# A change to a kernel

A Trainium2 kernel in Tile for eight cores. Each change is traced through the code before it is run; then its result is given, and at the end why.

## The inputs

From the reference program:

~~~python
D_MODEL = 1024
BATCH = 1
SEQ = 256
DEPTH = 1
MEM_LEN = 256
MOBA_HEADS = D_MODEL // 128
MOBA_HEAD_DIM = 64
MOBA_WIDTH = MOBA_HEADS * MOBA_HEAD_DIM
MOBA_BLOCK = 256
MOBA_TOPK = 3
MOBA_Q_CHUNK = 32
GLA_HEADS = 4
GLA_VAL_DIM = (D_MODEL // 2) // GLA_HEADS
GLA_KEY_DIM = GLA_VAL_DIM // 2
GLA_K_WIDTH = GLA_HEADS * GLA_KEY_DIM
GLA_V_WIDTH = GLA_HEADS * GLA_VAL_DIM
GLA_GATE_RANK = 16
GLA_GATE_TEMP = 16.0
GLA_CHUNK = 64
MIX_WIDTH = MOBA_WIDTH + GLA_V_WIDTH
IN_SPLITS = (MOBA_WIDTH, MOBA_WIDTH, MOBA_WIDTH, GLA_K_WIDTH, GLA_K_WIDTH, GLA_V_WIDTH, GLA_V_WIDTH, GLA_GATE_RANK)
IN_WIDTH = 3 * MOBA_WIDTH + 2 * GLA_K_WIDTH + 2 * GLA_V_WIDTH + GLA_GATE_RANK
XATTN_HEADS = 4
XATTN_HEAD_DIM = D_MODEL // XATTN_HEADS
D_FF = 4 * D_MODEL
LN_EPS = 1e-5
RMS_EPS = 1e-6
DEEPNORM_ALPHA = (2.0 * DEPTH) ** 0.25
DEEPNORM_BETA = (8.0 * DEPTH) ** -0.25
kernel_name = "hymba_moba_gla_deepnorm_layer"
_drawn_inputs = setup_float32
def setup_float32(seed: int = 0) -> dict:
    key = jax.random.key(0)
    ks = jax.random.split(key, 32)
    f32 = jnp.float32
    def nrm(k, shape, fan_in, gain=1.0):
        return jax.random.normal(k, shape, f32) * (gain * fan_in ** -0.5)
    L = DEPTH
    b = DEEPNORM_BETA
    in_gains = (1.0, 1.0, b, 1.0, 1.0, b, 1.0, 1.0)
    pieces = [nrm(ks[10 + i], (L, D_MODEL, w), D_MODEL, g) for i, (w, g) in enumerate(zip(IN_SPLITS, in_gains))]
    w_in = jnp.concatenate(pieces, axis=-1)
    xkv = jnp.concatenate([nrm(ks[20], (L, D_MODEL, D_MODEL), D_MODEL), nrm(ks[21], (L, D_MODEL, D_MODEL), D_MODEL, b)], axis=-1)
    return {
        "x": jax.random.normal(ks[0], (BATCH, SEQ, D_MODEL), f32),
        "mem": jax.random.normal(ks[1], (BATCH, MEM_LEN, D_MODEL), f32),
        "w_in": w_in,
        "w_gate_up": nrm(ks[2], (L, GLA_GATE_RANK, GLA_K_WIDTH), GLA_GATE_RANK),
        "b_gate": 0.1 * jax.random.normal(ks[3], (L, GLA_K_WIDTH), f32),
        "gla_norm_g": 1.0 + 0.02 * jax.random.normal(ks[4], (L, GLA_VAL_DIM), f32),
        "w_mix_o": nrm(ks[5], (L, MIX_WIDTH, D_MODEL), MIX_WIDTH, b),
        "ln1_g": 1.0 + 0.02 * jax.random.normal(ks[6], (L, D_MODEL), f32),
        "ln1_b": 0.02 * jax.random.normal(ks[7], (L, D_MODEL), f32),
        "w_xq": nrm(ks[8], (L, D_MODEL, D_MODEL), D_MODEL),
        "w_xkv": xkv,
        "w_xo": nrm(ks[9], (L, D_MODEL, D_MODEL), D_MODEL, b),
        "ln2_g": 1.0 + 0.02 * jax.random.normal(ks[22], (L, D_MODEL), f32),
        "ln2_b": 0.02 * jax.random.normal(ks[23], (L, D_MODEL), f32),
        "w_ff1": nrm(ks[24], (L, D_MODEL, D_FF), D_MODEL, b),
        "w_ff2": nrm(ks[25], (L, D_FF, D_MODEL), D_FF, b),
        "ln3_g": 1.0 + 0.02 * jax.random.normal(ks[26], (L, D_MODEL), f32),
        "ln3_b": 0.02 * jax.random.normal(ks[27], (L, D_MODEL), f32),
    }
def setup_float32(seed=0):
    import zlib
    import numpy as np
    out = dict(_drawn_inputs(seed))
    spreads = {}
    factors = {'w_gate_up': 2.839,
     'b_gate': 7.089,
     'gla_norm_g': 25.296,
     'ln1_g': 2.716,
     'ln1_b': 2.861,
     'ln2_g': 7.664,
     'ln2_b': 7.863,
     'ln3_g': 7.821,
     'ln3_b': 8.73}
    for name, (base, spread) in spreads.items():
        noise = np.random.default_rng([zlib.crc32(name.encode()), seed]).standard_normal(out[name].shape)
        drawn = base * np.exp(spread * noise) if base else spread * noise
        out[name] = __import__('jax').numpy.asarray(drawn.astype(out[name].dtype))
    for name, factor in factors.items():
        out[name] = (out[name] * factor).astype(out[name].dtype)
    return out
def setup_inputs():
    return {k: jnp.asarray(v).astype(jnp.bfloat16) for k, v in setup_float32(0).items()}
~~~

## The kernel

This version passes the check below.

~~~python
import ml_dtypes
import numpy as np
import concourse.bass as bass
import concourse.tile as tile
from concourse import mybir
BF = mybir.dt.bfloat16
F32 = mybir.dt.float32
AF = mybir.ActivationFunctionType
OP = mybir.AluOpType
AX = mybir.AxisListType
ET = mybir.EngineType
CORES = ("core_a", "core_b", "hbm")
PAIRS = ("core_a", "core_b")
ALPHA = 2.0 ** 0.25
LN_EPS = 1e-5
RMS_EPS = 1e-6
def input_shard_spec():
    return {
        "w_gate_up": (None, None, PAIRS),
        "b_gate": (None, PAIRS),
        "w_mix_o": (None, None, CORES),
        "w_xq": (None, None, PAIRS),
        "w_xo": (None, PAIRS, None),
        "w_ff1": (None, None, CORES),
        "w_ff2": (None, CORES, None),
    }
def _consts():
    bf = ml_dtypes.bfloat16
    p = np.arange(128)
    c = np.zeros((128, 260), np.float32)
    c[:, 0:128] = (p[None, :] >= p[:, None]) & (p[None, :] // 64 == p[:, None] // 64)
    c[:, 128:256] = (p[None, :] // 64 == p[:, None] // 64) / 128.0
    c[:, 256] = 1.0 / 1024
    c[:, 259] = 1.0 / 1024
    d = np.zeros((128, 1408), np.float32)
    for g in range(4):
        for q in range(4):
            for r4 in range(4):
                d[4 * g + r4 : 128 : 16, 32 * (4 * g + q) + 2 * (4 * r4 + q)] = 1
    for r in range(16):
        for k in range(8):
            d[16 * k + r, 512 + 128 * (k % 2) + 2 * (4 * r + k // 2)] = 1
    for r in range(16):
        d[r, 768 + 8 * r : 776 + 8 * r] = 1
    for i in range(2):
        for q in range(4):
            d[4 * i + q, 896 + 128 * i + 2 * q : 1024 + 128 * i : 8] = 1
    f = np.zeros((128, 130), np.float32)
    for r in range(8):
        f[2 * r, 0] = 1
        f[2 * r + 1, 1] = 1
        d[2 * r, 1152:1280] = 1
        d[2 * r + 1, 1280:1408] = 1
    f[:, 2:130] = (p[:, None] // 8 == p[None, :] // 8) / 4.0
    al = np.zeros((8, 128, 384), np.float32)
    for h in range(8):
        slope = 2.0 ** (-8.0 * (h + 1) / 8)
        for ti, (off, n) in enumerate(((0, 128), (128, 256))):
            e = (ti * 128 + p)[:, None] - np.arange(n)[None, :]
            al[h, :, off : off + n] = np.where(e >= 0, -slope * e, -1e30)
    return c.astype(bf), d.astype(bf), f, al.astype(bf)
def kernel(tc, ins, outs):
    nc = tc.nc
    G = [list(range(8))]
    pid = nc.partition_id()
    hh = pid // 2
    half = pid % 2
    cb, cd, cf, cal = _consts()
    tcb, tcd = nc.inline_tensor(cb, name="cbf"), nc.inline_tensor(cd, name="cbf2")
    tcf, tal = nc.inline_tensor(cf, name="cf32"), nc.inline_tensor(cal, name="calibi")
    V, A, P, T, SY = nc.vector, nc.scalar, nc.gpsimd, nc.tensor, nc.sync
    L, H = slice(0, 64), slice(64, 128)
    with (
        tc.sbuf_pool(name="sb", bufs=1) as sb,
        tc.psum_pool(name="pp", bufs=7) as pp,
        tc.psum_pool(name="pf", bufs=1) as pf,
    ):
        def S(name, shape, dt=BF):
            return sb.tile(shape, dt, name=name, tag=name)
        def ps(name):
            return pp.tile([128, 512], F32, name=name, tag="ps")
        def psb(name):
            return pp.tile([128, 1024], BF, name=name, tag="ps")
        def mm(out, lhsT, rhs, start=True, stop=True):
            T.matmul(out, lhsT, rhs, start=start, stop=stop)
        mixall = S("mixall", [128, 8, 256])
        v1all = S("v1all", [128, 8, 256])
        st1all = S("st1all", [16, 256], F32)
        attall = S("attall", [128, 8, 128])
        v2all = [S("v2all%d" % a, [128, 8, 128]) for a in range(2)]
        st2all = S("st2all", [16, 256], F32)
        ffall = [S("ffall%d" % a, [128, 1024]) for a in range(2)]
        x2all = S("x2all", [128, 2, 130])
        outall = [S("outall%d" % a, [128, 8, 256]) for a in range(2)]
        FILL = S("FILL", [128, 1])
        V.memset(FILL[:], 0.0)
        C = S("C", [128, 260])
        X = S("X", [128, 2, 1024])
        WI = S("WI", [128, 8, 608])
        P.memset(WI[:, :, 592:608], 0.0)
        WG = S("WG", [128, 64])
        P.memset(WG[:], 0.0)
        I = S("I", [128, 128])
        P.memset(I[:], 1.0)
        P.affine_select(I[:], I[:], [[-1, 128]], OP.is_equal, 0.0, base=0, channel_multiplier=1)
        I = I[:]
        ASD = S("ASD", [128, 2, 128])
        ASL = S("ASL", [128, 128])
        P.memset(ASD[:], 0.0)
        CE = S("CE", [128, 4], F32)
        P.memset(CE[:, 3:4], 60.0)
        P.memset(CE[:, 2:3], float(np.log(LN_EPS)))
        P.memset(CE[:, 0:1], LN_EPS / ALPHA**2)
        P.memset(CE[:, 1:2], RMS_EPS)
        EPS, REPS, LOGEPS, SIXTY = (CE[:, i : i + 1] for i in range(4))
        fb = pf.tile([128, 512], F32, name="fb", tag="fb")
        def fill(n):
            for _ in range(n):
                mm(fb[:], FILL[:].to_broadcast([128, 128]), FILL[:].to_broadcast([128, 512]))
        def after(d, earlier):
            tc.add_manual_dep(
                d.ins,
                earlier.ins.name,
                mybir.DependencyInfo(mybir.DependencyClass.Sync, mybir.DependencyReason.DATA),
                reason="keep the rings free for the exchange",
            )
        shared = [mixall, v1all, st1all, attall, *v2all, st2all, *ffall, x2all, *outall]
        with (
            tc.manual_schedule(engines={ET.PE, ET.DVE, ET.Activation, ET.SP}),
            tc.collective(replica_groups=G, shared_outs=[t[:] for t in shared], sems=14) as cc,
        ):
            sems = list(cc.sems)
            def bcast(out, in_, **kw):
                s = sems.pop(0)
                inc = cc.remote_dma_broadcast_einops(out, in_, remote_sem=s, **kw)
                trig = cc.last_trigger
                cc.wait_inc(s, inc, acquire=[out])
                return trig
            x = ins["x"][:][0].rearrange("(t p) c -> p t c", p=128)
            w_in = ins["w_in"][:][0].rearrange("(k p) f -> p k f", p=128)
            SY.dma_start(out=X[:, 0, 0:512], in_=x[:, 0, 0:512])
            A.dma_start(out=X[:, 0, 512:1024], in_=x[:, 0, 512:1024])
            SY.dma_start(out=X[:, 1, :], in_=x[:, 1, :])
            def wi(dst, n, src, eng=SY):
                eng.dma_start(out=WI[:, :, dst : dst + n], in_=w_in[:, :, bass.ds(src, n)])
            wi(576, 16, 3072, A)
            A.preload_act_table_set("natural_log_exp_and_others")
            wi(0, 64, pid * 64)
            wi(64, 64, 512 + pid * 64)
            for g in range(4):
                A.dma_start(out=WG[32 * g : 32 * g + 16], in_=ins["w_gate_up"][:][0])
            BG = S("BG", [128, 1])
            for p in (L, H):
                A.dma_start(out=BG[p, :], in_=ins["b_gate"][:].rearrange("o f -> f o"))
            wi(128, 64, 1536 + hh * 64)
            wi(192, 64, 1792 + hh * 64)
            AL = S("AL", [128, 384])
            SY.dma_start(out=AL[:], in_=tal[bass.ds(pid, 1)].rearrange("o p f -> (o p) f"))
            wi(448, 64, 2048 + (pid + 1 - 2 * half) * 64)
            wi(512, 64, 2048 + pid * 64)
            wi(320, 64, 2560 + pid * 64)
            wi(384, 64, 1024 + pid * 64)
            SY.dma_start(out=C[:], in_=tcb[:])
            GN = S("GN", [128, 1])
            for p in (L, H):
                SY.dma_start(out=GN[p, :], in_=ins["gla_norm_g"][:][:, bass.ds(half * 64, 64)].rearrange("o f -> f o"))
            MEM = S("MEM", [128, 2, 1024])
            SY.dma_start(out=MEM[:], in_=ins["mem"][:][0].rearrange("(t p) c -> p t c", p=128))
            VR = S("VR", [32, 128])
            for i, n in enumerate(("ln1_g", "ln1_b", "ln2_g", "ln2_b")):
                SY.dma_start(out=VR[8 * i : 8 * i + 8], in_=ins[n][:].rearrange("o (k f) -> (o k) f", k=8))
            WM = S("WM", [128, 8, 128])
            wm = ins["w_mix_o"][:][0]
            SY.dma_start(out=WM[L], in_=wm[0:512].rearrange("(k p) f -> p k f", p=64))
            SY.dma_start(out=WM[H], in_=wm[512:1024].rearrange("(k p) f -> p k f", p=64))
            xkv = ins["w_xkv"][:][0].rearrange("(k p) f -> p k f", p=128)
            wq = ins["w_xq"][:][0].rearrange("(k p) f -> p k f", p=128)
            WQ = S("WQ", [128, 8, 256])
            WK = S("WK", [128, 8, 256])
            WV = S("WV", [128, 8, 256])
            SY.dma_start(out=WK[:], in_=xkv[:, :, bass.ds(hh * 256, 256)])
            F = S("F", [16, 2], F32)
            FB = S("FB", [16, 256])
            E0, E1 = C[:, 256:258], C[:, 258:260]
            TRI = C[:, 0:128].bitcast(mybir.dt.uint16).rearrange("p (u t) -> p u t", u=2)
            SEL2, SELM, SELE, SEL2B = F[:, 0:2], FB[:, 0:128], FB[:, 128:256], FB[:, 0:256:128]
            def flip(dst, src, r, g, copy):
                t = psb("flip")
                for i in range(4):
                    k = 4 * g + i
                    T.transpose(t[:, i * 128 : i * 128 + 128], src[:, r, k * 128 : k * 128 + 128], I)
                return lambda: copy(
                    dst[:, 4 * g : 4 * g + 4, r * 128 : r * 128 + 128], t[:, 0:512].rearrange("p (k r) -> p k r", k=4)
                )
            fill(5)
            XT = S("XT", [128, 8, 256])
            for r in range(2):
                for g in range(2):
                    flip(XT, X, r, g, A.copy if g > r else V.tensor_copy)()
            gp = ps("gp")
            for k in range(8):
                g = slice(32 * (k % 4), 32 * (k % 4) + 32)
                mm(gp[g, 0:256], WI[:, k, 576:608], XT[:, k, :], start=k < 4, stop=k >= 4)
            BGF = S("BGF", [128, 1], F32)
            V.tensor_copy(BGF[:], BG[:])
            GLR = S("GLR", [128, 256])
            A.copy(GLR[:], gp[:, 0:256])
            mq = ps("mq")
            def moba(ks):
                for k in ks:
                    mm(mq[:, 0:256], WI[:, k, 0:128], XT[:, k, :], start=k == 0, stop=k == 7)
            def halves(name, lo):
                t = ps(name)
                for k in range(8):
                    for b, p in enumerate((L, H)):
                        mm(t[p, 0:128], WI[:, k, lo : lo + 64], XT[:, k, 128 * b : 128 * b + 128], start=k == 0, stop=k == 7)
                return t
            moba(range(5))
            zp = ps("zp")
            mm(zp[L, 0:128], WG[:], GLR[:, 0:128])
            mm(zp[H, 0:128], WG[:], GLR[:, 128:256])
            moba(range(5, 8))
            gq = halves("gq", 128)
            gk = halves("gk", 192)
            QK = S("QK", [64, 2, 256])
            ZA = S("ZA", [128, 128], F32)
            ZM = S("ZM", [128, 128], F32)
            A.activation(ZA[:], zp[:, 0:128], AF.Abs, bias=BGF[:])
            V.tensor_scalar(ZM[:], zp[:, 0:128], BGF[:], 0.0, OP.add, OP.min)
            V.tensor_scalar(QK[:, 0], mq[L, 0:256], 0.125, None, OP.mult)
            V.tensor_copy(QK[:, 1], mq[H, 0:256])
            ZE = S("ZE", [128, 128], F32)
            A.activation(ZE[:], ZA[:], AF.Exp, scale=-1.0)
            ZL = S("ZL", [128, 128], F32)
            A.activation(ZL[:], ZE[:], AF.Ln, bias=1.0)
            B = S("B", [128, 128], F32)
            V.tensor_tensor_scan(B[:], ZM[:], ZL[:], 0.0, OP.add, OP.subtract)
            sp = ps("sp")
            mm(sp[:, 0:128], I, AL[:, 0:128], stop=False)
            mm(sp[:, 128:384], I, AL[:, 128:384], start=False, stop=False)
            mm(sp[:, 0:128], QK[:, 0, 0:128], QK[:, 1, 0:128], start=False, stop=False)
            mm(sp[:, 128:384], QK[:, 0, 128:256], QK[:, 1, :], start=False)
            D = S("D", [128, 128], F32)
            D2 = S("D2", [128, 256], F32)
            ch = lambda a: a.rearrange("p (c t) -> p c t", c=2)
            V.tensor_tensor(ch(D[:]), ch(B[:]), ch(B[:])[:, :, 31:32].to_broadcast([128, 2, 64]), OP.subtract)
            P.tensor_scalar(D2[:, 0:64], B[:, 64:128], B[:, 63:64], None, OP.subtract)
            P.tensor_scalar(D2[:, 64:128], B[:, 0:64], B[:, 63:64], -1.0, OP.subtract, OP.mult)
            P.tensor_copy(D2[H, 128:256], B[H])
            V.tensor_scalar(D[:], D[:], 1280.0, -1280.0, OP.min, OP.max)
            V.tensor_scalar(D2[L, 128:256], B[L], B[L, 127:128], -1.0, OP.subtract, OP.mult)
            EX = S("EX", [128, 2, 128], F32)
            E2 = S("E2", [128, 256], F32)
            A.activation(EX[:, 0], D[:], AF.Exp, scale=1.0 / 16)
            A.activation(EX[:, 1], D[:], AF.Exp, scale=-1.0 / 16)
            A.activation(E2[:], D2[:], AF.Exp, scale=1.0 / 16)
            NM = [S("NM%d" % i, [128, 1], F32) for i in range(2)]
            SM = [S("SM%d" % i, [128, 1], F32) for i in range(2)]
            RS = [S("RS%d" % i, [128, 1], F32) for i in range(2)]
            PE_ = [S("PE_%d" % i, [128, 128 + 128 * i]) for i in range(2)]
            PN = S("PN", [128, 384])
            parts = ((0, 128), (128, 256))
            VV = S("VV", [128, 2, 128])
            VA = S("VA", [128, 2, 64])
            for i, (o, n) in enumerate(parts):
                V.tensor_reduce(NM[i][:], sp[:, o : o + n], AX.X, OP.max, negate=True)
            def weights(i):
                o, n = parts[i]
                A.activation(PE_[i][:], sp[:, o : o + n], AF.Exp, bias=NM[i][:], accum_out=SM[i][:])
            def normed(i):
                o, n = parts[i]
                V.reciprocal(RS[i][:], SM[i][:])
                V.tensor_scalar(PN[:, o : o + n], PE_[i][:], RS[i][:], 1.0 / ALPHA, OP.mult, OP.mult)
            QD = S("QD", [128, 2, 128])
            V.scalar_tensor_tensor(QD[:, 0], gq[:, 0:128], 0.125, EX[:, 0], OP.mult, OP.mult)
            V.tensor_tensor(QD[:, 1], gk[:, 0:128], EX[:, 1], OP.mult)
            Q2 = S("Q2", [128, 2, 64])
            Q3 = S("Q3", [64, 2, 128])
            V.scalar_tensor_tensor(Q2[:, 0], gq[:, 64:128], 0.125, E2[:, 0:64], OP.mult, OP.mult)
            V.tensor_tensor(Q2[:, 1], gk[:, 0:64], E2[:, 64:128], OP.mult)
            V.scalar_tensor_tensor(Q3[:, 0], gq[H, 0:128], 0.125, E2[H, 128:256], OP.mult, OP.mult)
            V.tensor_tensor(Q3[:, 1], gk[L, 0:128], E2[L, 128:256], OP.mult)
            pr = lambda a: a.rearrange("p (i t) -> p i t", i=2)
            vg = ps("vg")
            def vgla(r):
                for k in range(8):
                    mm(vg[:, r * 128 : r * 128 + 128], XT[:, k, r * 128 : r * 128 + 128], WI[:, k, 448:576], start=k == 0, stop=k == 7)
            va = {}
            def vmoba(r):
                if r == 0:
                    va[0] = ps("va")
                for k in range(8):
                    mm(va[0][:, r * 64 : r * 64 + 64], XT[:, k, r * 128 : r * 128 + 128], WI[:, k, 384:448], start=k == 0, stop=k == 7)
            GNF = S("GNF", [128, 1], F32)
            RC = S("RC", [128, 128], F32)
            SG = S("SG", [128, 128], F32)
            rp = ps("rp")
            def gate(ks):
                for k in ks:
                    for b, p in enumerate((L, H)):
                        mm(rp[p, 0:128], WI[:, k, 320:384], XT[:, k, 128 * b : 128 * b + 128], start=k == 0, stop=k == 7)
            vgla(0)
            vgla(1)
            gate(range(8))
            ad, al = [ps("ad%d" % b) for b in range(2)], ps("al")
            for b, p in enumerate((L, H)):
                for u in range(2):
                    c = slice(64 * u, 64 * u + 64)
                    mm(ad[b][c, 0:64], QD[p, 1, c], QD[p, 0, c])
            near = [ad[b][0:64, 64:128] for b in range(2)]
            for b, p in enumerate((L, H)):
                mm(near[b], Q2[p, 1], Q2[p, 0])
            mm(al[:, 0:128], Q3[:, 1], Q3[:, 0])
            weights(0)
            weights(1)
            A.copy(VV[:], vg[:, 0:256].rearrange("p (r e) -> p r e", r=2))
            A.activation(RC[:], rp[:, 0:128], AF.Relu, bias=SIXTY)
            A.copy(ASL[:], al[:, 0:128])
            A.activation(RC[:], RC[:], AF.Exp, scale=-1.0, bias=SIXTY)
            for b in range(2):
                V.copy_predicated(
                    ASD[:, b].rearrange("p (u t) -> p u t", u=2), TRI, ad[b][:, 0:64].unsqueeze(1).to_broadcast([128, 2, 64])
                )
            for b in range(2):
                V.tensor_copy(ASD[0:64, b, 64:128], near[b])
            op_ = ps("op")
            for j in range(2):
                e, c = slice(64 - 64 * j, 128 - 64 * j), slice(128 * j, 128 * j + 128)
                mm(op_[L, c], VV[:, 0, e], ASD[:, 0])
                mm(op_[H, c], VV[:, 0, e], ASL[:], stop=False)
                mm(op_[H, c], VV[:, 1, e], ASD[:, 1], start=False)
            OSQ = S("OSQ", [128, 256])
            A.activation(OSQ[:], op_[:, 0:256], AF.Square)
            A.activation(RC[:], RC[:], AF.Ln, bias=1.0)
            V.tensor_scalar(GNF[:], GN[:], 1.0 / ALPHA, None, OP.mult)
            normed(0)
            normed(1)
            pt = psb("pt")
            for i in range(3):
                T.transpose(pt[:, i * 128 : i * 128 + 128], PN[:, i * 128 : i * 128 + 128], I)
            mp = ps("mp")
            for j in range(2):
                mm(mp[:, 0:128], C[:, 128:256], OSQ[:, 128 * j : 128 * j + 128], start=j == 0, stop=j == 1)
            va = ps("va")
            for r in range(2):
                for k in range(8):
                    mm(va[:, r * 64 : r * 64 + 64], XT[:, k, r * 128 : r * 128 + 128], WI[:, k, 384:448], start=k == 0, stop=k == 7)
            PT = S("PT", [128, 384])
            V.tensor_copy(PT[:], pt[:, 0:384])
            A.activation(RC[:], RC[:], AF.Exp, scale=-1.0)
            V.scalar_tensor_tensor(SG[:], rp[:, 0:128], GNF[:], RC[:], OP.mult, OP.mult)
            RO = S("RO", [128, 128], F32)
            V.tensor_tensor(RO[:], op_[:, 0:128], SG[:], OP.mult)
            LM = S("LM", [128, 128], F32)
            A.activation(LM[:], mp[:, 0:128], AF.Ln, bias=REPS)
            A.copy(VA[:], va[:, 0:128].rearrange("p (r e) -> p r e", r=2))
            A.activation(LM[:], LM[:], AF.Exp, scale=-0.5)
            MT = S("MT", [128, 8, 256])
            flips = [flip(MT, MEM, 0, g, V.tensor_copy) for g in range(2)]
            MIX = S("MIX", [64, 256])
            MIG = S("MIG", [128, 128])
            mo = ps("mo")
            mm(mo[L, 0:256], VA[:, 0], PT[:, 0:256], stop=False)
            mm(mo[L, 128:256], VA[:, 1], PT[:, 256:384], start=False)
            flips += [flip(MT, MEM, 1, g, A.copy) for g in range(2)]
            i_mix = V.tensor_tensor(MIG[:], RO[:], LM[:], OP.mult)
            for b, p in enumerate((L, H)):
                bcast(mixall[H, :, 128 * b : 128 * b + 128], MIG[p], repeat="R p f -> S p R f")
            A.copy(MIX[:], mo[L, 0:256])
            bcast(mixall[L], MIX[:], repeat="R p f -> S p R f")
            wv = xkv[:, :, bass.ds(1024 + hh * 256, 256)]
            after(SY.dma_start(out=WQ[:], in_=wq), i_mix)
            SY.dma_start(out=WV[:, 0:4], in_=wv[:, 0:4])
            SY.dma_start(out=F[:], in_=tcf[0:16, 0:2])
            SY.dma_start(out=FB[:], in_=tcd[0:16, 1152:1408])
            C2 = S("C2", [128, 28, 32])
            CS = S("CS", [8, 256])
            RV = S("RV", [8, 256])
            G2R = S("G2R", [128, 2, 128])
            BQ = S("BQ", [128, 128], F32)
            WO = S("WO", [128, 2, 1024])
            wo = ins["w_xo"][:][0].rearrange("(k p) f -> p k f", p=128)
            W1 = S("W1", [128, 8, 512])
            w1 = ins["w_ff1"][:][0].rearrange("(k p) f -> p k f", p=128)
            W2 = S("W2", [128, 4, 1024])
            w2 = ins["w_ff2"][:][0].rearrange("(k p) f -> p k f", p=128)
            for f in flips:
                f()
            vp_ = psb("vecs")
            T.transpose(vp_[:, 0:32], VR[:], I[0:32, 0:32])
            VC = S("VC", [128, 32])
            V.tensor_copy(VC[:], vp_[:, 0:32])
            VF = S("VF", [128, 3], F32)
            V.tensor_copy(VF[:].unsqueeze(2), VC[:, 0:24].rearrange("p (i k) -> p i k", k=8)[:, :, bass.ds(pid, 1)])
            GB1 = S("GB1", [128, 8, 2])
            GB2 = S("GB2", [128, 8, 2])
            for i, t in enumerate((GB1, GB2)):
                V.tensor_scalar(t[:, :, 0], VC[:, 16 * i : 16 * i + 8], -1.0, None, OP.mult)
                V.tensor_copy(t[:, :, 1], VC[:, 16 * i + 8 : 16 * i + 16])
            KT = S("KT", [128, 2, 256])
            VM = S("VM", [128, 2, 256])
            def keys(d):
                t = ps("kt")
                for k in range(8):
                    mm(t[:, 0:256], WK[:, k, d * 128 : d * 128 + 128], MT[:, k, :], start=k == 0, stop=k == 7)
                A.mul(KT[:, d], t[:, 0:256], 1.0 / 16)
            vm = {}
            def values(m, ks=range(8)):
                if ks[0] == 0:
                    vm[m] = ps("vm")
                for k in ks:
                    mm(vm[m][:, 0:256], MT[:, k, m * 128 : m * 128 + 128], WV[:, k, :], start=k == 0, stop=k == 7)
                if ks[-1] == 7:
                    A.copy(VM[:, m], vm[m][:, 0:256])
            keys(0)
            y1 = ps("y1")
            mm(y1[:, 0:256], I, XT[:, bass.ds(pid, 1), :].rearrange("p o r -> p (o r)"), stop=False)
            for k in range(8):
                mm(y1[:, 0:256], WM[:, k, :], mixall[:, k, :], start=False, stop=k == 7)
            V1 = S("V1", [128, 256])
            A.mul(V1[:], y1[:, 0:256], VF[:, 0:1])
            bcast(v1all[:], V1[:], repeat="R p f -> S p R f")
            def sums(name, sq, yb):
                t = ps(name + "p")
                mm(t[0:2, 0:256], E1, sq[:], stop=False)
                mm(t[0:2, 0:256], E0, yb[:], start=False)
                st = S(name, [2, 256], F32)
                return st, V.tensor_copy(st[:], t[0:2, 0:256])
            sq1, yb1 = S("sq1", [128, 256]), S("yb1", [128, 256])
            A.activation(sq1[:], y1[:, 0:256], AF.Square)
            V.tensor_copy(yb1[:], y1[:, 0:256])
            keys(1)
            gb = ps("gb")
            for d in range(2):
                for k in range(8):
                    mm(gb[:, 2 * d : 2 * d + 2], WQ[:, k, d * 128 : d * 128 + 128], GB1[:, k, :], start=k == 0, stop=k == 7)
            BQC = S("BQC", [128, 4])
            V.tensor_copy(BQC[:], gb[:, 0:4])
            st1, i_st1 = sums("st1", sq1, yb1)
            bcast(st1all[:], st1[:], repeat="R p f -> S (R p) f")
            after(SY.dma_start(out=WV[:, 4:8], in_=wv[:, 4:8]), i_st1)
            SY.dma_start(out=WO[:], in_=wo)
            SY.dma_start(out=W1[:], in_=w1)
            SY.dma_start(out=C2[:], in_=tcd[:, 0:896].rearrange("p (i m) -> p i m", i=28))
            SY.dma_start(out=CS[:], in_=tcd[0:8, 896:1152])
            for i, n in enumerate(("ln3_g", "ln3_b")):
                SY.dma_start(out=RV[4 * i : 4 * i + 4], in_=ins[n][:].rearrange("o (q f) -> (o q) f", q=4))
            for i, n in enumerate(("ln2_g", "ln2_b")):
                SY.dma_start(out=G2R[:, i, :], in_=ins[n][:][:, bass.ds(pid * 128, 128)].to_broadcast([128, 128]))
            SY.dma_start(out=BQ[:], in_=tcf[:, 2:130])
            ba = ps("ba")
            for i in range(2):
                for d in range(2):
                    lhsT = BQC[:, 2 * d + i : 2 * d + i + 1].to_broadcast([128, 128])
                    mm(ba[:, 256 * i : 256 * i + 256], lhsT, KT[:, d], start=d == 0, stop=d == 1)
            BA = S("BA", [128, 2, 256], F32)
            A.copy(BA[:], ba[:].rearrange("p (i m) -> p i m", i=2))
            mine = bass.ds(half * 128, 128)
            qp = [ps("qp%d" % d) for d in range(2)]
            QT = S("QT", [128, 2, 128])
            def query(d):
                for k in range(8):
                    mm(qp[d][:, 0:128], WQ[:, k, d * 128 : d * 128 + 128], v1all[:, k, mine], start=k == 0, stop=k == 7)
                (A.copy if d == 0 else V.tensor_copy)(QT[:, d], qp[d][:, 0:128])
            values(0, range(4))
            query(0)
            query(1)
            ST1H = S("ST1H", [16, 128], F32)
            P.tensor_copy(ST1H[:], st1all[:, mine])
            def split(st, eng):
                hi, lo = S("STH", [16, 256]), S("STL", [16, 256])
                eng.tensor_copy(hi[:], st[:])
                eng.tensor_tensor(lo[:], st[:], hi[:], OP.subtract)
                return hi, lo
            STH, STL = split(st1all, P)
            rt = ps("rs1p")
            mm(rt[:, 0:2], ST1H[:], SEL2)
            rs1 = S("rs1", [128, 4], F32)
            V.tensor_copy(rs1[:, 0:1], rt[:, 0:1])
            V.scalar_tensor_tensor(rs1[:, 2:3], rs1[:, 0:1], rs1[:, 0:1], rt[:, 1:2], OP.mult, OP.subtract, reverse1=True)
            query(1)
            A.activation(rs1[:, 2:3], rs1[:, 2:3], AF.Ln, bias=EPS)
            A.activation(rs1[:, 2:3], rs1[:, 2:3], AF.Exp, scale=-0.5)
            xs = ps("xs")
            for d in range(2):
                mm(xs[:, 0:256], QT[:, d], KT[:, d], start=d == 0, stop=d == 1)
            mbm, mbe = ps("mbm"), ps("mbe")
            values(0, range(4, 8))
            for t, sel in ((mbm, SELM), (mbe, SELE)):
                mm(t[:, 0:256], sel, STH[:], stop=False)
                mm(t[:, 0:256], sel, STL[:], start=False)
            XA = S("XA", [128, 256], F32)
            XB = S("XB", [128, 256], F32)
            XS = S("XS", [128, 256], F32)
            XW = S("XW", [128, 256], F32)
            V.scalar_tensor_tensor(XW[:], BA[:, 0], rs1[:, 0:1], xs[:, 0:256], OP.mult, OP.add)
            V.scalar_tensor_tensor(XS[:], XW[:], rs1[:, 2:3], BA[:, 1], OP.mult, OP.add)
            XM = S("XM", [128, 1], F32)
            XR = S("XR", [128, 1], F32)
            V.tensor_reduce(XM[:], XS[:], AX.X, OP.max, negate=True)
            XP = S("XP", [128, 256])
            A.activation(XP[:], XS[:], AF.Exp, bias=XM[:], accum_out=XR[:])
            values(1)
            A.copy(XA[:], mbm[:, 0:256])
            A.activation(XB[:], XA[:], AF.Square)
            V.reciprocal(XR[:], XR[:])
            V.tensor_scalar(XP[:], XP[:], XR[:], 1.0 / ALPHA, OP.mult, OP.mult)
            xpt = psb("xpt")
            for m in range(2):
                T.transpose(xpt[:, m * 128 : m * 128 + 128], XP[:, m * 128 : m * 128 + 128], I)
            fill(2)
            XPT = S("XPT", [128, 2, 128])
            V.tensor_copy(XPT[:], xpt[:, 0:256].rearrange("p (m r) -> p m r", m=2))
            V.tensor_tensor(XB[:], mbe[:, 0:256], XB[:], OP.subtract)
            xo = ps("xo")
            for d in range(2):
                for m in range(2):
                    mm(xo[:, d * 128 : d * 128 + 128], VM[:, m, d * 128 : d * 128 + 128], XPT[:, m], start=m == 0, stop=m == 1)
            fill(2)
            XO = S("XO", [128, 2, 128])
            V.tensor_copy(XO[:], xo[:, 0:256].rearrange("p (d r) -> p d r", d=2))
            V.tensor_tensor(XA[:], y1[:, 0:256], XA[:], OP.subtract)
            A.activation(XB[:], XB[:], AF.Ln, bias=EPS)
            A.activation(XB[:], XB[:], AF.Exp, scale=-0.5)
            X1 = S("X1", [128, 256])
            ATT = S("ATT", [128, 8, 128])
            for j in range(4):
                t = ps("aop")
                for i in range(2):
                    f = 2 * j + i
                    for d in range(2):
                        mm(t[:, i * 128 : i * 128 + 128], WO[:, d, f * 128 : f * 128 + 128], XO[:, d], start=d == 0, stop=d == 1)
                i_att = (V.tensor_copy if j % 2 == 0 else A.copy)(ATT[:, 2 * j : 2 * j + 2, :], t[:, 0:256].rearrange("p (i r) -> p i r", i=2))
            bcast(attall[:], ATT[:], rearrange="R p S f -> S p R f")
            after(SY.dma_start(out=W2[:, 0:2], in_=w2[:, 0:2]), i_att)
            V.tensor_tensor(XA[:], XA[:], XB[:], OP.mult)
            V.tensor_scalar(X1[:], XA[:], VF[:, 0:1], VF[:, 1:2], OP.mult, OP.add)
            gw = ps("gw")
            for f in range(4):
                for k in range(8):
                    mm(gw[:, 2 * f : 2 * f + 2], W1[:, k, f * 128 : f * 128 + 128], GB2[:, k, :], start=k == 0, stop=k == 7)
            GWC = S("GWC", [128, 8])
            A.copy(GWC[:], gw[:, 0:8])
            gwt = psb("gwt")
            for f in range(4):
                T.transpose(gwt[0:2, f * 128 : f * 128 + 128], GWC[:, 2 * f : 2 * f + 2], I)
            GW = S("GW", [2, 512])
            A.copy(GW[:], gwt[0:2, 0:512])
            y2 = [ps("y2%d" % a) for a in range(2)]
            V2 = S("V2", [128, 256])
            hs_ = [slice(0, 128), slice(128, 256)]
            for a in range(2):
                mm(y2[a][:, 0:128], I, X1[:, hs_[a]], stop=False)
            fill(1)
            for a in range(2):
                for h in range(4):
                    mm(y2[a][:, 0:128], I, attall[:, 2 * h + a, :], start=False, stop=h == 3)
            for a in range(2):
                if a == 0:
                    A.mul(V2[:, hs_[a]], y2[a][:, 0:128], VF[:, 2:3])
                else:
                    V.tensor_scalar(V2[:, hs_[a]], y2[a][:, 0:128], VF[:, 2:3], None, OP.mult)
                bcast(v2all[a][:], V2[:, hs_[a]], repeat="R p f -> S p R f")
            t = ps("rows")
            for i in range(2):
                mm(t[:, 256 * i : 256 * i + 256], CS[:, 128 * i : 128 * i + 128], RV[:])
            sq2, yb2 = S("sq2", [128, 256]), S("yb2", [128, 256])
            for a in range(2):
                A.activation(sq2[:, hs_[a]], y2[a][:, 0:128], AF.Square)
                V.tensor_copy(yb2[:, hs_[a]], y2[a][:, 0:128])
            st2, i_st2 = sums("st2", sq2, yb2)
            after(SY.dma_start(out=W2[:, 2:4], in_=w2[:, 2:4]), i_st2)
            bcast(st2all[:], st2[:], repeat="R p f -> S (R p) f")
            G2A = S("G2A", [128, 2, 128])
            V.tensor_scalar(G2A[:], G2R[:], ALPHA, None, OP.mult)
            STH, STL = split(st2all, V)
            MSR = S("MSR", [2, 256])
            u0 = ps("u0")
            u1 = [ps("u1%d" % j) for j in range(2)]
            HS = [S("HS%d" % a, [128, 4, 128]) for a in range(2)]
            def u_at(f, a):
                return u0[:, f * 128 : f * 128 + 128] if a == 0 else u1[f // 2][:, f % 2 * 128 : f % 2 * 128 + 128]
            def ff1(a, f):
                for k in range(8):
                    first = k == 0 and (f == 0 or (a == 1 and f == 2))
                    mm(u_at(f, a), W1[:, k, f * 128 : f * 128 + 128], v2all[a][:, k, :], start=first, stop=False)
            def correct(a, f):
                mm(u_at(f, a), GW[:, f * 128 : f * 128 + 128], MSR[:, hs_[a]], start=False, stop=f == 3 or (a == 1 and f == 1))
            def square(a, j):
                ur = S("ur%d%d" % (a, j), [128, 2, 128])
                src = u0[:, 256 * j : 256 * j + 256] if a == 0 else u1[j][:, 0:256]
                A.activation(ur[:], src.rearrange("p (f r) -> p f r", f=2), AF.Relu)
                V.tensor_tensor(HS[a][:, 2 * j : 2 * j + 2], ur[:], ur[:], OP.mult)
            PART = [S("PART%d" % a, [128, 1024]) for a in range(2)]
            f2 = {}
            def ff2(a, n, fs, at=0, w=256):
                if fs[0] == 0:
                    f2[a, n, at] = ps("f2")
                t = f2[a, n, at]
                cs = slice(256 * n + at, 256 * n + at + w)
                for f in fs:
                    mm(t[:, 0:w], HS[a][:, f], W2[:, f, cs], start=f == 0, stop=f == 3)
                if fs[-1] == 3:
                    (V.tensor_copy if a == 1 and (n % 2 == 0 or at) else A.copy)(PART[a][:, cs], t[:, 0:w])
            ROWS = S("ROWS", [128, 2, 256])
            A.copy(ROWS[:], t[:].rearrange("p (i f) -> p i f", i=2))
            fill(2)
            y2t = psb("y2t")
            for a in range(2):
                T.transpose(y2t[:, hs_[a]], yb2[:, hs_[a]], I)
            for f in range(3):
                ff1(0, f)
            m2 = ps("m2")
            for a in range(2):
                for t in (STH, STL):
                    mm(m2[:, 2 * a : 2 * a + 2], t[:, hs_[a]], SEL2B, start=a == 0 and t is STH, stop=a == 1 and t is STL)
            s2 = S("s2", [128, 2, 4], F32)
            sb2 = S("sb2", [128, 2, 2])
            V.tensor_copy(s2[:, :, 0:2], m2[:, 0:4].rearrange("p (a m) -> p a m", a=2))
            V.tensor_tensor(s2[:, :, 2], s2[:, :, 0], s2[:, :, 0], OP.mult)
            V.tensor_tensor(s2[:, :, 2], s2[:, :, 1], s2[:, :, 2], OP.subtract)
            V.tensor_scalar(s2[:, :, 2], s2[:, :, 2], LN_EPS / ALPHA**2, None, OP.add)
            A.activation(s2[:, :, 3], s2[:, :, 2], AF.Ln)
            A.activation(s2[:, :, 3], s2[:, :, 3], AF.Exp, scale=0.5)
            V.tensor_copy(sb2[:, :, 0], s2[:, :, 0])
            V.tensor_copy(sb2[:, :, 1], s2[:, :, 3])
            ff1(0, 3)
            ff1(1, 0)
            ff1(1, 1)
            msp = psb("msp")
            for a in range(2):
                T.transpose(msp[0:2, hs_[a]], sb2[:, a], I)
            V.tensor_copy(MSR[:], msp[0:2, 0:256])
            X2 = S("X2", [128, 2, 130])
            XC = S("XC", [128, 2, 128], F32)
            P.memset(X2[:, :, 128:129], 0.0)
            def residual_rows(a):
                V.scalar_tensor_tensor(X2[:, a, 129:130], s2[:, a, 2:3], LN_EPS, s2[:, a, 2:3], OP.mult, OP.mult)
                V.tensor_scalar(XC[:, a], y2t[:, hs_[a]], s2[:, a, 0:1], s2[:, a, 3:4], OP.subtract, OP.mult)
                V.tensor_tensor(XC[:, a], XC[:, a], G2A[:, 0], OP.mult)
                V.scalar_tensor_tensor(X2[:, a, 0:128], G2A[:, 1], s2[:, a, 2:3], XC[:, a], OP.mult, OP.add)
            residual_rows(0)
            residual_rows(1)
            bcast(x2all[:], X2[:], rearrange="R (S r) a f -> S (R r) a f")
            ff1(1, 2)
            for f in range(4):
                correct(0, f)
            square(0, 0)
            square(0, 1)
            ff1(1, 3)
            for f in range(4):
                correct(1, f)
            square(1, 0)
            square(1, 1)
            for n in range(4):
                ff2(0, n, range(4))
            bcast(ffall[0][:], PART[0][:], rearrange="R (S p) f -> S (R p) f")
            for n in range(3):
                ff2(1, n, range(4))
            ff2(1, 3, range(4), 0, 128)
            ff2(1, 3, range(4), 128, 128)
            bcast(ffall[1][:], PART[1][:], rearrange="R (S p) f -> S (R p) f")
            Y3 = [S("Y3%d" % a, [128, 256], F32) for a in range(2)]
            Z3 = [S("Z3%d" % a, [128, 256]) for a in range(2)]
            BS = [S("BS%d" % a, [128, 8], F32) for a in range(2)]
            f3 = [S("f3%d" % a, [128, 6], F32) for a in range(2)]
            C3 = C2[:].rearrange("p i m -> p (i m)")
            y3 = [ps("y3%d" % a) for a in range(2)]
            cp = [ps("cp%d" % a) for a in range(2)]
            def residual(a):
                for kk in range(2):
                    mm(
                        y3[a][:, 128 * kk : 128 * kk + 128],
                        C3[:, 512 + 128 * kk : 640 + 128 * kk],
                        x2all[:, a, 0:128],
                        start=kk == 0,
                        stop=False,
                    )
                mm(cp[a][:, 0:2], C3[:, 768:896], x2all[:, a, 128:130], stop=False)
            def total(a):
                for q in range(4):
                    for g in range(4):
                        mm(
                            y3[a][32 * g : 32 * g + 32, 0:256],
                            C2[:, 4 * g + q, :],
                            ffall[a][:, 256 * q : 256 * q + 256],
                            start=False,
                            stop=q == 3,
                        )
                V.bn_stats(BS[a][:, 0:6], y3[a][:, 0:256])
                V.bn_aggr(BS[a][:, 6:8], BS[a][:, 0:6])
                V.scalar_tensor_tensor(BS[a][:, 7:8], BS[a][:, 6:7], BS[a][:, 6:7], BS[a][:, 7:8], OP.mult, OP.add)
            def moments(a):
                mm(cp[a][:, 0:2], BQ[:], BS[a][:, 6:8], start=False)
                V.tensor_scalar(f3[a][:, 0:1], cp[a][:, 0:1], cp[a][:, 0:1], cp[a][:, 1:2], OP.mult, OP.subtract)
                A.activation(f3[a][:, 1:2], f3[a][:, 0:1], AF.Ln, scale=-1.0)
                A.activation(f3[a][:, 2:3], f3[a][:, 1:2], AF.Exp, scale=-0.5)
            def centre(a):
                V.scalar_tensor_tensor(Y3[a][:], y3[a][:, 0:256], cp[a][:, 0:1], ROWS[:, 0], OP.subtract, OP.mult)
            def scale(a):
                V.scalar_tensor_tensor(Z3[a][:], Y3[a][:], f3[a][:, 2:3], ROWS[:, 1], OP.mult, OP.add)
                bcast(outall[a][0::2], Z3[a][0::2], repeat="R p f -> S p R f")
            residual(0)
            total(0)
            residual(1)
            moments(0)
            centre(0)
            total(1)
            scale(0)
            moments(1)
            centre(1)
            scale(1)
            o = outs[0][:][0].rearrange("(a R r) (q f) -> a (r q) R f", a=2, R=8, q=4)
            for a in range(2):
                SY.dma_start(out=o[a], in_=outall[a][0::2])
~~~

## The check

Each version is built for the chip and then run in the instruction-level simulator with its race detector on. The run must end, and the outputs must be finite and agree with the reference within bounds. A version can fail by a data race, a semaphore race, a deadlock, NaN or inf, wrong values, a read of memory that it has not written, or a refusal by the build. The simulator fills memory that was never written with NaN and refuses most reads of bytes that still belong to an earlier tile. Tile gives a tile its slot at its first write; tiles of one tag take their slots in the order in which the code first writes them, while other ready work may be reordered; a deadlock over slots is found when the kernel is built.

## Change 1, to the kernel above

~~~diff
--- before.py
+++ after.py
@@ -147,8 +147,9 @@
             A.preload_act_table_set("natural_log_exp_and_others")
             wi(0, 64, pid * 64)
             wi(64, 64, 512 + pid * 64)
-            for g in range(4):
-                A.dma_start(out=WG[32 * g : 32 * g + 16], in_=ins["w_gate_up"][:][0])
+            SY.dma_start(
+                out=WG[:].rearrange("(g r) f -> g r f", g=4)[:, 0:16], in_=ins["w_gate_up"][:].to_broadcast([4, 16, 64])
+            )
             BG = S("BG", [128, 1])
             for p in (L, H):
                 A.dma_start(out=BG[p, :], in_=ins["b_gate"][:].rearrange("o f -> f o"))
@@ -478,7 +479,6 @@
             rs1 = S("rs1", [128, 4], F32)
             V.tensor_copy(rs1[:, 0:1], rt[:, 0:1])
             V.scalar_tensor_tensor(rs1[:, 2:3], rs1[:, 0:1], rs1[:, 0:1], rt[:, 1:2], OP.mult, OP.subtract, reverse1=True)
-            query(1)
             A.activation(rs1[:, 2:3], rs1[:, 2:3], AF.Ln, bias=EPS)
             A.activation(rs1[:, 2:3], rs1[:, 2:3], AF.Exp, scale=-0.5)
             xs = ps("xs")
~~~

### Trace

1. The hunks.
   - Hunk 1 replaces four DMAs on the Activation queue, `WG[32 * g : 32 * g + 16]`, with one on SP. Its destination is `WG[:].rearrange("(g r) f -> g r f", g=4)[:, 0:16]` and its source is `ins["w_gate_up"][:].to_broadcast([4, 16, 64])`. It touches WG, bf16 [128, 64], 128 bytes per partition.
   - Hunk 2 drops the second `query(1)`, between the first rs1 instructions and `xs`. It touches qp[1], QT[:, 1], PE and VectorE.

2. Hunk 2: does anything need the removed call? The earlier `query(0)` and `query(1)` each run k = 0..7 with start at k = 0 and stop at k = 7, and then copy into QT[:, d]. The removed call recomputed the same product from WQ and `v1all[:, k, mine]`, neither of which changes in between. Both qp tiles were first written earlier, so the call took no new slot of the seven. The remaining copy writes QT[:, 1] before `mm(xs[:, 0:256], QT[:, d], KT[:, d])`, and Tile orders that read. The waits that go are PE waiting for the first copy of qp[1] and the second copy waiting for PE; both belong only to the repeat. The `values(0, range(4))` group is open in its own bank and is untouched. This hunk is harmless.

3. Hunk 1, source: w_gate_up is sharded over PAIRS, four ways, so each core holds [1, 16, 64]. The broadcast gives [4, 16, 64] with step 0 on the first dimension. It is a source in DRAM, and the Trainium skill's DMA page allows a source to repeat. The destination has the same shape, 4 x 16 x 64, with equal dtypes, so there is no cast that would need GpSimd. The source closes.

4. Hunk 1, ordering: `P.memset(WG[:], 0.0)` writes all of WG first, and `mm(zp[L, 0:128], WG[:], GLR[:, 0:128])` reads it later. Tile generates both waits from the WG accesses, and moving to SP does not remove them. SP now waits there for the Pool memset; Pool waits on nothing from SP to run it, so no cycle forms. By the named region, the order is sound.

5. Hunk 1, destination: which partitions does this pattern reach? The view has dimension g of count 4 stepping 32 partitions, r of count 16 stepping one whole partition, and f of count 64. Only g is dimension 0. The old slices had 16 partitions in dimension 0 and 64 elements after it. The new r is a non-leading dimension that steps partitions.

6. The Trainium skill's DMA page says of such an SBUF-side pattern that it builds and runs, but the partition comes from dimension 0 alone and later steps run inside that partition's row. It names a view of this kind, and an exception only for a destination walked through a DGE shape register, which no line here sets up. The 16-partition groups cannot merge into one dimension either, since partitions 16..31 of each group are skipped.

7. By hand. For g = 0, r = 0, the 64 values go to partition 0, bytes 0..127 of WG, which is right. For r = 1 the step is one row, 64 elements, so the bytes are 128..255 of partition 0, past WG's row, instead of partition 1. For r = 8 they are 1024..1151, and for r = 15 they are 1920..2047. For g = 3 the same happens on partition 96. Only partitions 0, 32, 64 and 96 of WG get data; the other 60 intended rows keep the memset zero.

8. Consequence: zp is WG.T @ GLR, where GLR holds 16 gate rows in each of four groups. With rows 1..15 zero, only rank 0 of 16 contributes. ZA, ZM, B, the decays D and D2, and so QD, Q2 and Q3 change. Every value stays finite, because the memset leaves zeros and D is clamped to ±1280. w_gate_up is scaled by 2.839, so the lost terms are large, and the GLA half of the mix changes visibly.

9. Could it be met earlier as a race? The stray 1920 bytes per partition land in whatever follows WG; I, ASD and ASL are written by Pool nearby. Their addresses are not printed, so an unordered overlap there is possible but not established. A refusal by the builder is likewise not shown: the rule describes a pattern that builds.

10. Forecast: hunk 2 should be neutral. Hunk 1 leaves 60 of 64 gate rows zero on any schedule, which points to wrong finite values; a race on the stray bytes or a refusal ranks behind. The doubt is whether the simulator resolves the partition step flat, in which case the copy would equal the old four.

Verdict before the run: it gives wrong values (chance of passing: 42 in 100).

### Result

The version read memory that it had not written, or went out of bounds.

~~~text
concourse.bass_interp.WorkerFailure: Worker process crashed during simulation: 1 (exit code 1), 2 (exit code 1), 3 (exit code 1), 4 (exit code 1), 5 (exit code 1), 6 (exit code 1), 7 (exit code 1), 8 (exit code 1)
Worker 1 raised ValueError: WG_128: access pattern [[2048, 4], [1, 1024]] at element offset 0, with 2-byte elements, spans bytes [0, 2048) of each partition, counted from the tensor's first byte there, but the tensor's bytes there are [0, 128). On trn2 a run past the end does not wrap into the next partition: it lands on whatever is allocated after the tensor in the same one. Keep the access inside the tensor, or allocate one tensor that covers the whole range
(The other workers' errors are in this exception's `raised`, and on stderr.)
~~~

## Why change 1 failed

Another version passed the same check. Against the failing version:

~~~diff
--- before.py
+++ after.py
@@ -147,12 +147,11 @@
             A.preload_act_table_set("natural_log_exp_and_others")
             wi(0, 64, pid * 64)
             wi(64, 64, 512 + pid * 64)
-            SY.dma_start(
-                out=WG[:].rearrange("(g r) f -> g r f", g=4)[:, 0:16], in_=ins["w_gate_up"][:].to_broadcast([4, 16, 64])
-            )
+            SY.dma_start(out=WG[0:16], in_=ins["w_gate_up"][:][0])
+            for g in range(1, 4):
+                P.tensor_copy(WG[32 * g : 32 * g + 16], WG[0:16])
             BG = S("BG", [128, 1])
-            for p in (L, H):
-                A.dma_start(out=BG[p, :], in_=ins["b_gate"][:].rearrange("o f -> f o"))
+            A.dma_start(out=BG[L, :], in_=ins["b_gate"][:].rearrange("o f -> f o"))
             wi(128, 64, 1536 + hh * 64)
             wi(192, 64, 1792 + hh * 64)
             AL = S("AL", [128, 384])
@@ -163,8 +162,7 @@
             wi(384, 64, 1024 + pid * 64)
             SY.dma_start(out=C[:], in_=tcb[:])
             GN = S("GN", [128, 1])
-            for p in (L, H):
-                SY.dma_start(out=GN[p, :], in_=ins["gla_norm_g"][:][:, bass.ds(half * 64, 64)].rearrange("o f -> f o"))
+            SY.dma_start(out=GN[H, :], in_=ins["gla_norm_g"][:][:, bass.ds(half * 64, 64)].rearrange("o f -> f o"))
             MEM = S("MEM", [128, 2, 1024])
             SY.dma_start(out=MEM[:], in_=ins["mem"][:][0].rearrange("(t p) c -> p t c", p=128))
             VR = S("VR", [32, 128])
@@ -203,7 +201,8 @@
                 g = slice(32 * (k % 4), 32 * (k % 4) + 32)
                 mm(gp[g, 0:256], WI[:, k, 576:608], XT[:, k, :], start=k < 4, stop=k >= 4)
             BGF = S("BGF", [128, 1], F32)
-            V.tensor_copy(BGF[:], BG[:])
+            for p in (L, H):
+                V.tensor_copy(BGF[p], BG[L])
             GLR = S("GLR", [128, 256])
             A.copy(GLR[:], gp[:, 0:256])
             mq = ps("mq")
@@ -333,7 +332,8 @@
             OSQ = S("OSQ", [128, 256])
             A.activation(OSQ[:], op_[:, 0:256], AF.Square)
             A.activation(RC[:], RC[:], AF.Ln, bias=1.0)
-            V.tensor_scalar(GNF[:], GN[:], 1.0 / ALPHA, None, OP.mult)
+            for p in (L, H):
+                V.tensor_scalar(GNF[p], GN[H], 1.0 / ALPHA, None, OP.mult)
             normed(0)
             normed(1)
             pt = psb("pt")
~~~

The fault is the destination `WG[:].rearrange("(g r) f -> g r f", g=4)[:, 0:16]`. WG is bf16 [128, 64], so one row is 64 elements, 128 bytes. The view has g of count 4 at step 32 × 64 = 2048 elements, r of count 16 at step 64, and f of count 64. Since r's step equals f's length, the two merge, and the pattern becomes the message's `[[2048, 4], [1, 1024]]`: 4 partitions, each with a run of 1024 elements, bytes 0 to 2047, against the tensor's 0 to 127. The checker refuses a run past the tensor's end inside a partition.

The deciding rule is in the Trainium skill's SBUF and DMA pages, and the message repeats it: partitions come from dimension 0 alone, and later steps run along the same partition.

The repair's first hunk cures this. `SY.dma_start(out=WG[0:16], ...)` walks 16 partitions in dimension 0, and each `P.tensor_copy(WG[32 * g : 32 * g + 16], WG[0:16])` does the same for g = 1 to 3.

A chip would be harmed, by the DMA page: such a DMA builds, runs and puts the data in unrelated bytes. Here 1920 bytes on each of partitions 0, 32, 64 and 96 would land past WG, and 60 wanted rows would stay zero. Not run on a chip.

The trace in hindsight. Steps 5 to 7 reached the cause with the right numbers: "the bytes are 128..255 of partition 0, past WG's row", up to 2047. The error is in step 9, which weighed only a race or a builder refusal for the stray bytes and never asked whether an access out of bounds is itself reported. The check's own list does not name that failure, as the result line does, but step 7's end at byte 2047 against a 128-byte row meets it before any matmul reads WG. Step 8's wrong values assumed the run would get past the DMA.

Step 10 compounded it with the doubt that the simulator "resolves the partition step flat", which put the chance of passing at 42; the message shows it does not.

Step 4 was also loose: it called the ordering sound "by the named region", while the bytes written lie largely outside that region. Step 9's race was only raised as possible; the stray run is gone in the passing version. Step 9 is also wrong that ASL is written by Pool: Pool writes I and ASD, while ASL is written by `A.copy(ASL[:], al[:, 0:128])`. Steps 2 and 3 stand: the passing version's diff does not restore the second `query(1)`, and the message faults the destination WG, not the broadcast source.

To carry over. When several SBUF DMAs are folded into one through a rearranged view, write out step and count of each dimension: if a dimension after the first steps a whole row and merges with the next into one run, as r and f do here, multiply out the run per partition and compare it with the tensor's bytes there; exceeding them is an out-of-bounds access first, wrong values second.
